# A change to a kernel

A Trainium2 kernel in Tile. Each change is traced through the code before it is run; then its result is given, and at the end why.

## The inputs

From the reference program:

~~~python
D_MODEL = 1024
BATCH = 1
SEQ = 512
DEPTH = 1
PLE_DIM = 256
D_FF = 4 * D_MODEL
EPS = 1e-6
RET_HEADS = 4
RET_DK = 128
RET_DV = 256
RET_CHUNK = 128
RET_QK = RET_HEADS * RET_DK
RET_V = RET_HEADS * RET_DV
ATT_PATTERNS = ((128, 1), (512, 4), (2048, 16))
N_GROUPS = len(ATT_PATTERNS)
ATT_HEADS = 4
ATT_HD = 128
ATT_W = ATT_HEADS * ATT_HD
ROPE_THETA = 10000.0
N_BRANCH = 2
IN_SIZES = (RET_QK, RET_QK, RET_V, RET_V,
            N_GROUPS * ATT_W, N_GROUPS * ATT_W, N_GROUPS * ATT_W,
            N_BRANCH * D_MODEL)
D_IN = int(sum(IN_SIZES))
IN_OFFSETS = tuple(int(o) for o in np.cumsum(IN_SIZES)[:-1])
kernel_name = "hybrid_gated_retention_dilated_attn_block"
_drawn_inputs = setup_inputs
def setup_inputs(seed: int = 0) -> dict:
    key = jax.random.key(seed)
    ks = jax.random.split(key, 20)
    f32 = jnp.float32
    def nrm(k, shape, scale):
        return jax.random.normal(k, shape, f32) * scale
    def gain(k, shape):
        return 1.0 + 0.02 * jax.random.normal(k, shape, f32)
    return {
        "x": nrm(ks[0], (BATCH, SEQ, D_MODEL), 1.0),
        "p": nrm(ks[1], (DEPTH, BATCH, SEQ, PLE_DIM), 1.0),
        "w_in": nrm(ks[2], (DEPTH, D_MODEL, D_IN), D_MODEL ** -0.5),
        "b_gate": nrm(ks[3], (DEPTH, N_BRANCH * D_MODEL), 0.01),
        "g_mix": gain(ks[4], (DEPTH, D_MODEL)),
        "q_gain": gain(ks[5], (DEPTH, N_GROUPS, ATT_HD)),
        "k_gain": gain(ks[6], (DEPTH, N_GROUPS, ATT_HD)),
        "ret_gn": gain(ks[7], (DEPTH, RET_V)),
        "w_ret_out": nrm(ks[8], (DEPTH, RET_V, D_MODEL), RET_V ** -0.5),
        "w_att_out": nrm(ks[9], (DEPTH, ATT_W, D_MODEL), ATT_W ** -0.5),
        "w_o": nrm(ks[10], (DEPTH, D_MODEL, D_MODEL), D_MODEL ** -0.5),
        "g_mlp": gain(ks[11], (DEPTH, D_MODEL)),
        "w_up": nrm(ks[12], (DEPTH, D_MODEL, D_FF), D_MODEL ** -0.5),
        "w_down": nrm(ks[13], (DEPTH, D_FF, D_MODEL), D_FF ** -0.5),
        "g_ple": gain(ks[14], (DEPTH, D_MODEL)),
        "w_ple_proj": nrm(ks[15], (DEPTH, PLE_DIM, D_MODEL), PLE_DIM ** -0.5),
        "w_ple_gate": nrm(ks[16], (DEPTH, D_MODEL, D_MODEL), D_MODEL ** -0.5),
    }
def setup_inputs(seed=0):
    import zlib
    import numpy as np
    out = dict(_drawn_inputs(seed))
    spreads = {}
    factors = {'b_gate': 28.29,
     'g_mix': 4.202,
     'q_gain': 39.781,
     'k_gain': 39.525,
     'ret_gn': 21.755,
     'g_mlp': 12.223,
     'g_ple': 200.0,
     'p': 8.0,
     'w_ple_proj': 8.0,
     'w_ple_gate': 8.0}
    for name, (base, spread) in spreads.items():
        noise = np.random.default_rng([zlib.crc32(name.encode()), seed]).standard_normal(out[name].shape)
        drawn = base * np.exp(spread * noise) if base else spread * noise
        out[name] = __import__('jax').numpy.asarray(drawn.astype(out[name].dtype))
    for name, factor in factors.items():
        out[name] = (out[name] * factor).astype(out[name].dtype)
    return out
~~~

## The kernel

This version passes the check below. Parts that the changes do not touch are left out, as marked.

~~~python
from contextlib import ExitStack
import numpy as np
import concourse.bacc as bacc
import concourse.bass as bass
import concourse.tile as tile
from concourse import mybir
from concourse.bass_utils import run_bass_kernel_spmd
from concourse.masks import make_identity
F32 = mybir.dt.float32
F32R = mybir.dt.float32r
AF = mybir.ActivationFunctionType
ALU = mybir.AluOpType
AX = mybir.AxisListType
P = 128
S = 512
D = 1024
NT = S // P
KD = D // P
DFF = 4 * D
NF = DFF // 512
H = 4
HD = 128
NG = 3
DIL = 4
EPS = 1e-6
SCALE = HD ** -0.5
NEG = -3.0e38
WARM = 10
GG = (2, 4)
RQ, RK, RV, RG = 0, 512, 1024, 2048
AQ, AK, AV = 3072, 4608, 6144
GR, GA = 7680, 8704
def shape_constants():
    f = np.float32
    pos = np.arange(S, dtype=f)
    lin = np.arange(64, dtype=f) * f(1 / 63)
    ret = (1 / (10000.0 ** lin.astype(np.float64)).astype(f)).astype(f)
    rope = np.power(10000.0, (-np.arange(0, HD, 2, dtype=f) / f(HD)).astype(np.float64)).astype(f)
    cst = np.zeros((2, S, 2, HD), f)
    for n, fr in enumerate((rope, ret)):
        ang = (pos[:, None] * fr[None]).astype(np.float64)
        c, s = np.cos(ang).astype(f), np.sin(ang).astype(f)
        cst[n, :, 0] = np.concatenate([c, c], 1)
        cst[n, :, 1] = np.concatenate([-s, s], 1)
    i, j = np.arange(P)[:, None], np.arange(P)[None]
    mask = np.full((P, 4 * P), NEG, f)
    mask[:, 0:P][j >= i] = 0.0
    mask[:, P : 2 * P][j <= i] = 0.0
    mask[:, 2 * P : 3 * P][j <= i] = 0.0
    mask[:, 3 * P :][(j <= i) & ((i - j) % 4 == 0)] = 0.0
    log_g = np.log1p(-np.exp2(-5.0 - np.arange(H, dtype=np.float64)))
    dec = np.zeros((P, 2 * H + 1, P), f)
    for h in range(H):
        dec[:, h] = np.where(i <= j, np.exp(log_g[h] * np.maximum(j - i, 0)) * HD ** -0.5, 0.0)
        dec[:, H + h] = np.exp(log_g[h] * (j + 1))
        dec[:, 2 * H, h] = np.exp(log_g[h] * (P - 1 - i[:, 0])) * HD ** -0.5
    return {"c_rot": cst.reshape(2 * S, 2 * HD), "c_mask": mask, "c_dec": dec.reshape(P, -1)}
CHUNK_DECAY = [float(np.exp(P * np.log1p(-np.exp2(-5.0 - h)))) for h in range(H)]
def R(ap):
    return ap.bitcast(F32R)
class Block:
    def __init__(self, ctx, tc, a):
        self.tc, self.nc, self.a = tc, tc.nc, a
        pool = lambda n, b, **k: ctx.enter_context(tc.tile_pool(name=n, bufs=b, **k))
        self.const = pool("const", 1)
        self.wraw = pool("wraw", 6)
# ... lines 67 to 69 left out
        self.tabp = pool("tabp", 4)
        self.sm = pool("sm", 8)
        self.psg = pool("psg", 4, space=bass.MemoryType.PSUM)
        self.psa = pool("psa", 4, space=bass.MemoryType.PSUM)
        self.dram = pool("dram", 1, space=bass.MemoryType.DRAM)
# ... lines 75 to 78 left out
        self.done = set()
        self.pinned = False
        self.hook = None
        self.plan, self.raws, self.loaded, self.used = [], [], [], 0
    def later(self, lag, fn, key=None):
        self.queue.append((self.clock + lag, fn, key))
    def pop(self, i):
        _, fn, key = self.queue.pop(i)
        fn()
        if key is not None:
            self.done.add(key)
    def tick(self):
        self.clock += 1
        for i, (ready, _, _) in enumerate(self.queue):
            if ready <= self.clock:
                self.pop(i)
                return
    def force(self, key):
        while key not in self.done:
            self.pop(0)
    def nm(self, s):
        self.n += 1
        return f"{s}{self.n}"
    def big(self, s="b"):
        return self.bigp.tile([P, 4, 512], F32, tag="big", name=self.nm(s))
    def tmp(self, s="t"):
        return self.tmpp.tile([P, 512], F32, tag="tmp", name=self.nm(s))
    def small(self, w, s="s"):
        return self.sm.tile([P, w], F32, tag=f"sm{w}", name=self.nm(s))
    def bank(self, s="pa"):
        return self.psa.tile([P, 512], F32, tag="psa", name=self.nm(s))
    def gbank(self, s="pg"):
        return self.psg.tile([P, 512], F32, tag="psg", name=self.nm(s))
    def evac(self, out, in_, scale=None):
# ... lines 113 to 119 left out
    AHEAD = 2
    def plan_rows(self, w, c0, nk, r0=0):
        for u in range(nk // 2):
            self.plan.append((w[r0 + 256 * u : r0 + 256 * (u + 1), c0 : c0 + 512], None))
    def plan_seven(self, w, r0):
# ... lines 125 to 136 left out
        for u in range(2):
            self.plan.append(((q(0, 0, u), q(0, 1, u)), None))
    def plan_cols(self, w, c0, nk):
        for u in range(nk // 4):
            self.plan.append((w[512 * u : 512 * (u + 1), c0 : c0 + 256], None))
    def fetch(self, n):
        while len(self.raws) < min(len(self.plan), n):
            src, g0 = self.plan[len(self.raws)]
            add = None
            if isinstance(src, tuple):
                src, add = src[0], src[1:]
            if src is None:
                self.raws.append((self.raws[add[0]][0], add[1]))
                continue
            raw = self.wraw.tile([P, 1024], F32, tag="raw", name=self.nm("raw"))
            k = src.shape[0] // P
            raw = raw.rearrange("p (k n) -> p k n", k=k)
            rows = lambda v: v.rearrange("(k p) n -> p k n", p=P)
            self.nc.sync.dma_start(raw, rows(src))
            if add is not None:
                g0 = self.wraw.tile([P, 1024], F32, tag="raw", name=self.nm("raw2")).rearrange("p (k n) -> p k n", k=k)
                self.nc.sync.dma_start(g0, rows(add[0]))
            self.raws.append((raw, g0))
    def ahead(self, n):
        while len(self.loaded) < min(len(self.plan), self.used + n):
            i = len(self.loaded)
            self.fetch(i + 1)
            raw, g0 = self.raws[i]
            src = self.plan[i][0]
            if isinstance(src, tuple) and src[0] is None:
                self.nc.vector.tensor_tensor(raw, raw, self.raws[g0][0], op=ALU.subtract)
                g0 = None
            elif isinstance(src, tuple):
                self.nc.vector.tensor_tensor(raw, raw, g0, op=ALU.add)
                g0 = None
            self.loaded.append(self.split_unit(raw, g0))
    def units(self, n):
        self.ahead(n + (0 if self.pinned else self.AHEAD))
        out = self.loaded[self.used : self.used + n]
        self.used += n
        return out
    def split_unit(self, raw, g0):
        nc = self.nc
        k = raw.shape[1]
        hi = self.wsp.tile([P, 1024], F32, tag="whi", name=self.nm("whi")).rearrange("p (k n) -> p k n", k=k)
        lo = self.wsp.tile([P, 1024], F32, tag="wlo", name=self.nm("wlo")).rearrange("p (k n) -> p k n", k=k)
        if g0 is None:
            for i in range(k) if self.pinned else [slice(0, k)]:
                if self.hook is not None:
                    self.hook(i)
                self.pin(nc.scalar.activation(R(hi[:, i]), raw[:, i], AF.Copy))
                nc.vector.tensor_tensor(R(lo[:, i]), raw[:, i], hi[:, i], op=ALU.subtract)
        else:
            for i in range(k):
                g = self.gcol[:, g0 + i : g0 + i + 1]
                self.pin(nc.scalar.activation(R(hi[:, i]), raw[:, i], AF.Copy, scale=g))
                nc.vector.scalar_tensor_tensor(R(lo[:, i]), raw[:, i], g, hi[:, i], op0=ALU.mult, op1=ALU.subtract)
        return R(hi), R(lo)
    def cols_gemm_halves(self, act, nk, consume, need):
        banks = [self.gbank() for _ in range(4)]
        nu = nk // 4
        us = self.units(2 * nu)
        for half in range(2):
# ... lines 200 to 202 left out
            for n in range(4):
# ... lines 204 to 211 left out
                if half == 1:
                    consume(n, banks[n])
    def mm3(self, ps, sh, sl, mh, ml, first, last, more=False):
        t = self.nc.tensor
        t.matmul(ps, sh, mh, start=first, stop=False, skip_group_check=more)
        t.matmul(ps, sh, ml, start=False, stop=False, skip_group_check=more)
        t.matmul(ps, sl, mh, start=False, stop=last, skip_group_check=more)
    def rows_gemm(self, act, nk, consume, perm=False, group=2, need=None, halves=False):
        banks = [None] * NT
        nu = nk // 2
        for u0 in range(0, nu, group):
            us = self.units(min(group, nu - u0))
            for t in range(NT):
                if need is not None:
                    need(t)
                if u0 == 0:
                    banks[t] = self.gbank()
                cols = [slice(0, 512)] if not (halves and t == NT - 1) else [slice(0, 256), slice(256, 512)]
                for c in cols:
                    if c.start:
                        banks[t] = self.gbank()
                    for u, (wh, wl) in enumerate(us):
                        for k in range(2):
                            kk = 2 * (u0 + u) + k
                            sh, sl = self.stat(act, kk, t, perm)
                            self.mm3(banks[t][:, c], sh, sl, wh[:, k, c], wl[:, k, c], kk == 0, kk == nk - 1)
                        if u0 + u < nu - 1:
                            self.tick()
                    if u0 + len(us) == nu:
                        if len(cols) > 1:
                            consume(t, banks[t], c)
                        else:
                            consume(t, banks[t])
                        self.tick()
# ... lines 246 to 251 left out
    def cols_gemm(self, act, nk, consume):
        banks = [self.gbank(), self.gbank()]
        nu = nk // 4
        us = self.units(nu)
        for n in range(2):
            for u, (wh, wl) in enumerate(us):
                for k in range(4):
# ... lines 259 to 265 left out
                    if k % 2:
                        self.tick()
    def pin(self, ins):
        if self.pinned:
            self.tc.keep_in_program_order(ins)
    def rstd(self, ss, w, count):
        v, r = self.small(w, "v"), self.small(w, "r")
        self.nc.vector.tensor_scalar(v, ss, 1.0 / count, EPS, op0=ALU.mult, op1=ALU.add)
        self.nc.gpsimd.tensor_tensor(r, v, self.mhalf[:, :w], op=ALU.pow)
        return r
    def split_T(self, src, t, gcol, c, dst):
        nc = self.nc
        for part in src:
            n = part.shape[1] // P
            ps = self.bank("pt")
            for k in range(n):
                nc.tensor.transpose(ps[:, k * P : (k + 1) * P], part[:, k * P : (k + 1) * P], self.ident)
            for k in range(n):
                if gcol is None:
                    break
                i, o = ps[:, k * P : (k + 1) * P], slice(t * P, (t + 1) * P)
                kk = c + k
                g = gcol(kk)
                hi, lo = dst[0][kk // 4][:, kk % 4, o], dst[1][kk // 4][:, kk % 4, o]
                nc.scalar.activation(R(hi), i, AF.Copy, scale=g)
                nc.vector.scalar_tensor_tensor(R(lo), i, g, hi, op0=ALU.mult, op1=ALU.subtract)
            if gcol is None:
                pv = ps.rearrange("p (k t) -> p k t", k=4)
                hi, lo = (d[c // 4][:, :, t * P : (t + 1) * P] for d in dst)
                self.pin(nc.scalar.activation(R(hi), pv, AF.Copy))
                nc.vector.tensor_tensor(R(lo), pv, hi, op=ALU.subtract)
            c += n
    def norm_T(self, x, t, goff, dst, key, lag):
        nc = self.nc
        ss = self.small(2, "ss")
        for h in range(2):
            j = self.tmp("j")
            self.pin(nc.scalar.activation(j, x[:, h * 512 : (h + 1) * 512], AF.Square, accum_out=ss[:, h : h + 1]))
        s1 = self.small(1, "s1")
        nc.vector.tensor_tensor(s1, ss[:, 0:1], ss[:, 1:2], op=ALU.add)
        r = self.rstd(s1, 1, D)
        for h in range(2):
            y = self.tmp("y")
            nc.vector.tensor_scalar(y, x[:, h * 512 : (h + 1) * 512], r, None, op0=ALU.mult)
            gain = None if goff is None else lambda k: self.gcol[:, goff + k : goff + k + 1]
            self.later(lag, lambda y=y, h=h: self.split_T([y], t, gain, 4 * h, dst), (key, t, h))
    def new_act(self, nbig, s):
        return ([self.big(s + "h") for _ in range(nbig)], [self.big(s + "l") for _ in range(nbig)])
    def setup(self):
        nc, a = self.nc, self.a
        self.gcol = self.const.tile([P, 48], F32, name="gcol")
        nc.sync.dma_start(self.gcol, a["vec_cols"])
        xr = [self.big("xr") for _ in range(2)]
        self.x_cols = [xr[k // 4][:, k % 4] for k in range(KD)]
        for u in range(KD // 2):
            src, _ = self.plan[u]
            raw = self.wraw.tile([P, 1024], F32, tag="raw", name=self.nm("raw")).rearrange("p (k n) -> p k n", k=2)
            for k in range(2):
                c = slice((2 * u + k) * P, (2 * u + k + 1) * P)
                nc.sync.dma_start(self.x_cols[2 * u + k], a["x_cols"][c])
                nc.sync.dma_start(raw[:, k], src[k * P : (k + 1) * P])
            self.raws.append((raw, None))
        self.x_tiles = []
        xb = [self.big("x") for _ in range(2)]
        for t in range(NT):
            v = xb[t // 2].rearrange("p (t c) n -> p t (c n)", t=2)[:, t % 2]
            nc.sync.dma_start(v, a["x"][0, t * P : (t + 1) * P])
            self.x_tiles.append(v)
        self.ident = self.const.tile([P, P], F32, name="ident")
        make_identity(nc, self.ident)
        warm = self.tmp("warm")
        nc.vector.memset(warm, 0.0)
        wb, wps = warm.bitcast(mybir.dt.bfloat16), self.bank("warm")
        for _ in range(WARM):
            nc.tensor.matmul(wps, wb[:, :P], wb[:, :512], start=True, stop=True)
        self.mhalf = self.const.tile([P, H], F32, name="mhalf")
        nc.gpsimd.memset(self.mhalf, -0.5)
    def load_tables(self):
# ... lines 344 to 349 left out
        mg = self.big("mg")
        self.mask = mg[:, 0]
        nc.sync.dma_start(self.mask, a["c_mask"])
        gv = mg.rearrange("p a b -> p (a b)")[:, 512:].rearrange("p (n w) -> p n w", n=4)
        for n, name in enumerate(("q_gain", "k_gain")):
            g = a[name][0]
            nc.sync.dma_start(gv[:, 2 * n], bass.AP(tensor=g.tensor, offset=g.offset, ap=[[0, P], [1, NG * HD]]))
            for half in range(2):
                nc.sync.dma_start(
                    gv[:, 2 * n + 1].rearrange("p (g e) -> p g e", g=NG)[:, :, half * 64 : half * 64 + 64],
                    bass.AP(tensor=g.tensor, offset=g.offset + 64 * (1 - half), ap=[[0, P], [HD, NG], [1, 64]]))
        self.gains = gv
    def first_panel(self, consume):
        nc = self.nc
# ... lines 364 to 370 left out
        self.pinned = True
# ... lines 372 to 375 left out
        self.pinned = False
        banks = [self.gbank() for _ in range(NT)]
        def part(t, k):
            wh, wl = us[k // 2]
            sh, sl = self.stat(self.hT, k, t, False)
            self.mm3(banks[t], sh, sl, wh[:, k % 2], wl[:, k % 2], k == 0, k == KD - 1)
        for k in range(KD // 2):
            for t in range(NT):
                part(t, k)
        self.token_factors()
        for t in range(NT):
            for k in range(KD // 2, KD):
                part(t, k)
            consume(t, banks[t])
            self.ahead(1 + t // 2)
            self.tick()
    def embed(self):
        nc = self.nc
        pT = self.big("pT")
        raw = self.big("praw")[:, 0:2]
        nc.sync.dma_start(raw, self.a["p_cols"].rearrange("(k p) t -> p k t", p=P))
        hi, lo = pT[:, 0:2], pT[:, 2:4]
        nc.scalar.activation(R(hi), raw, AF.Copy)
        nc.vector.tensor_tensor(R(lo), raw, hi, op=ALU.subtract)
        self.pp_dram = self.dram.tile([S, D], F32, name="pp_dram", tag="pp_dram")
        for half in range(2):
            def store(t, ps):
                o = self.tmp("pp")
                self.evac(o, ps)
                nc.sync.dma_start(self.pp_dram[t * P : (t + 1) * P, 512 * half : 512 * (half + 1)], o)
            self.rows_gemm(([hi], [lo]), 2, store)
    def token_factors(self):
        nc = self.nc
        ss = self.small(NT, "ss")
        for t in range(NT):
            j = self.big("j").rearrange("p a b -> p (a b)")[:, :D] if t == 0 else j
            nc.scalar.activation(j, self.x_tiles[t], AF.Square, accum_out=ss[:, t : t + 1])
        v = self.small(NT, "v")
        self.r = self.const.tile([P, NT], F32, name="r")
        nc.vector.tensor_scalar(v, ss, 1.0 / D, EPS, op0=ALU.mult, op1=ALU.add)
        nc.gpsimd.tensor_tensor(self.r, v, self.mhalf[:, :NT], op=ALU.pow)
        d = self.dram.tile([S, 1], F32, name="r_dram", tag="r_dram")
        nc.sync.dma_start(d.rearrange("(t p) c -> p (t c)", p=P), self.r)
        self.r_perm = self.const.tile([P, NT], F32, name="r_perm")
        nc.sync.dma_start(self.r_perm, d.rearrange("(l r) c -> l (r c)", r=DIL))
    def spread_factors(self):
        ps = self.bank("pc")
        for t in range(NT):
            self.nc.tensor.transpose(ps[:, t * P : (t + 1) * P], self.r[:, t : t + 1].to_broadcast([P, P]), self.ident)
        self.r_free = self.tabp.tile([P, S], F32, tag="tab", name="r_free")
        self.nc.scalar.activation(self.r_free, ps, AF.Copy)
    def rotate(self, zn, C, Sn):
        nc = self.nc
        t1, t2, o = self.tmp("ro"), self.tmp("ro"), self.tmp("ro")
        v4 = lambda ap: ap.rearrange("p (h e) -> p h e", h=H)
        bc = lambda ap, w: ap.unsqueeze(1).to_broadcast([P, H, w])
        nc.vector.tensor_tensor(v4(t1), v4(zn), bc(C, HD), op=ALU.mult)
        for half in range(2):
            o0, i0 = half * 64, 64 - half * 64
            nc.vector.tensor_tensor(v4(t2)[:, :, o0 : o0 + 64], v4(zn)[:, :, i0 : i0 + 64],
                                    bc(Sn[:, o0 : o0 + 64], 64), op=ALU.mult)
        nc.vector.tensor_tensor(o, t1, t2, op=ALU.add)
        return o
    def heads_T(self, rots, perm, lag):
        out = self.big("hT")
        def head(h):
# ... lines 442 to 451 left out
    def tables(self, g, n):
        C = self.tabp.tile([P, NT, HD], F32, tag="tab", name=self.nm("C"))
        Sn = self.tabp.tile([P, NT, HD], F32, tag="tab", name=self.nm("S"))
# ... lines 455 to 459 left out
    def att_proj(self, g, n):
        nc = self.nc
        lazy = g == 0 and n == 0
        tabs = [] if lazy else [self.tables(g, n)]
        rots = []
        def consume(t, ps):
            ss = self.small(H, "ss")
            j = self.tmp("j")
            zn = self.tmp("zn")
            nc.scalar.activation(zn, ps, AF.Copy, scale=self.r[:, t : t + 1])
            ps = zn
            for h in range(H):
                c = slice(h * HD, (h + 1) * HD)
                nc.scalar.activation(j[:, c], ps[:, c], AF.Square, accum_out=ss[:, h : h + 1])
            r = self.rstd(ss, H, HD)
            nc.vector.tensor_tensor(zn.rearrange("p (h e) -> p h e", h=H), zn.rearrange("p (h e) -> p h e", h=H),
                                    r.unsqueeze(2).to_broadcast([P, H, HD]), op=ALU.mult)
            if not tabs:
                tabs.append(self.tables(g, n))
            C, Sn = tabs[0]
            rots.append(self.rotate(zn, C[:, t], Sn[:, t]))
        if lazy:
            self.first_panel(consume)
        else:
            self.rows_gemm(self.hT, KD, consume)
        return self.heads_T(rots, g > 0, 12)
    def v_proj(self, perm):
        v = self.big("v")
        r = self.r_perm if perm else self.r
        self.rows_gemm(self.hT, KD, lambda t, ps: self.evac(v[:, t], ps, r[:, t : t + 1]), perm=perm)
        return v
# ... lines 491 to 504 left out
    def transpose4(self, e):
        ps = self.bank("pe")
        for k in range(4):
            self.nc.tensor.transpose(ps[:, k * P : (k + 1) * P], e[:, k * P : (k + 1) * P], self.ident)
        pT = self.tmp("pT")
        self.evac(pT, ps)
        return pT
    def attention(self, g):
        nc = self.nc
        qT = self.att_proj(g, 0)
        kT = self.att_proj(g, 1)
        v = self.v_proj(g > 0)
        oT = self.big("oT")
        st = self.const.tile([P, NT, 2, H], F32, name=f"st{g}")
        def scores(r):
# ... lines 520 to 559 left out
    def to_strided(self, st):
        nc = self.nc
        d = self.dram.tile([S, 2 * H], F32, name="st_dram", tag="st_dram")
        nc.sync.dma_start(d.rearrange("(a u) c -> u a c", u=P), st.rearrange("p a k h -> p a (k h)"))
        out = self.const.tile([P, NT, 2, H], F32, name="st0p")
        nc.sync.dma_start(out.rearrange("p r k h -> p (r k h)"), d.rearrange("(l r) c -> l (r c)", r=DIL))
        return out
    def merge(self, groups, oh, ol):
        nc = self.nc
        groups[0] = (groups[0][0], self.to_strided(groups[0][1]))
        t3 = lambda s: self.sm.tile([P, NT, H], F32, tag="sm16", name=self.nm(s))
# ... lines 571 to 591 left out
        cs = []
        for g in range(NG):
            c = t3("c")
            nc.vector.tensor_tensor(c, es[g], inv, op=ALU.mult)
            cs.append(c)
        accs = [None] * H
        nat = lambda ap: ap.rearrange("p (l r) -> p r l", r=DIL)
        def weigh(h, g):
            self.force(("att", g, NT - 1))
            ps = self.bank("pc")
            for r in range(DIL):
                nc.tensor.transpose(ps[:, r * P : (r + 1) * P],
                                    cs[g][:, r, h : h + 1].to_broadcast([P, P]), self.ident)
            t = self.tmp("mt")
            nc.vector.tensor_tensor(t, groups[g][0][:, h], ps, op=ALU.mult)
            if g == 0:
                accs[h] = t
                return
            n = self.tmp("mt")
            nc.vector.tensor_tensor(n, accs[h], t, op=ALU.add)
            accs[h] = n
            if g == NG - 1:
                av = n.rearrange("p (r l) -> p r l", r=DIL)
                nc.scalar.activation(R(nat(oh[:, h])), av, AF.Copy)
                nc.vector.tensor_tensor(R(nat(ol[:, h])), av, nat(oh[:, h]), op=ALU.subtract)
        for h in range(H):
            for g in range(NG):
                self.later(8, lambda h=h, g=g: weigh(h, g), ("O", h, g))
    def ret_proj(self, extra=None):
        rots = []
        def consume(t, ps):
            z = self.tmp("rz")
            self.nc.scalar.activation(z, ps, AF.Copy, scale=self.r[:, t : t + 1])
            rots.append(self.rotate(z, self.rc[:, 1, t, :HD], self.rc[:, 1, t, HD:]))
            if extra is not None:
                extra(t, rots[t])
        self.rows_gemm(self.hT, KD, consume)
        return self.heads_T(rots, False, 7)
    def retention(self):
        nc = self.nc
        v4 = lambda ap: ap.rearrange("p (h e) -> p h e", h=H)
        inner = self.tabp.tile([P, H, P], F32, tag="tab", name="inner")
        qdec = self.tabp.tile([P, H, P], F32, tag="tab", name="qdec")
        kdec = self.const.tile([P, H], F32, name="kdec")
# ... lines 636 to 639 left out
        def decayed(t, k):
            if t < NT - 1:
                nc.vector.tensor_tensor(v4(kd[:, t]), v4(k), kdec.unsqueeze(2).to_broadcast([P, H, HD]), op=ALU.mult)
# ... lines 643 to 649 left out
        A = ([], [])
        for pr in range(2):
            v = self.v_proj(False)
            G = self.big("G")
            def consume(t, ps):
                s = self.tmp("sg")
                r = self.r[:, t : t + 1]
                nc.scalar.activation(s, ps, AF.Sigmoid, scale=r)
                nc.vector.scalar_tensor_tensor(G[:, t], ps, r, s, op0=ALU.mult, op1=ALU.mult)
# ... lines 659 to 706 left out
    def mix(self, A, O):
        nc = self.nc
        mx = self.new_act(2, "m")
        self.spread_factors()
        for c in range(0, 4, 2):
            parts = {}
            for br, act, nk, bo in (("a", O, H, 40), ("r", A, KD, 32)):
                for cc in (c, c + 1):
                    sg = []
                    def gate(n, ps):
                        s = self.tmp("gs")
                        b = bo + 2 * cc + n
                        nc.vector.tensor_tensor(s, ps, self.r_free, op=ALU.mult)
                        nc.scalar.activation(s, s, AF.Sigmoid, bias=self.gcol[:, b : b + 1])
                        sg.append(s)
# ... lines 722 to 756 left out
        hi, lo, src = w(U[0][j]), w(U[1][j]), z[:, 1:8].rearrange("p a b -> p (a b)")
        nc.scalar.activation(R(hi), src, AF.Copy)
        nc.vector.tensor_tensor(R(lo), src, hi, op=ALU.subtract)
    def seven_gemm(self, U, xs, ready):
        nc = self.nc
        LEFT = {1: 3, 2: 4, 3: 0, 4: 6, 5: 1, 6: 5, 7: 2}
        banks = {}
        def product(m, bank, u, first, last):
            (wh, wl), = self.units(1)
            for p in range(2):
                if first:
                    banks[bank, p] = self.gbank() if m in (3, 4) else self.bank("pb")
                ps = banks[bank, p]
                for k in range(2):
                    kk = 2 * u + k
                    c = slice(LEFT[m] * 256 + p * P, LEFT[m] * 256 + (p + 1) * P)
                    sh, sl = (R(U[i][kk].rearrange("p a b -> p (a b)")[:, c]) for i in range(2))
                    self.mm3(ps, sh, sl, wh[:, k], wl[:, k], first and k == 0, last and k == 1, m != bank)
                self.tick()
        X = lambda i, j, p: xs[2 * i + p][:, 512 * j : 512 * (j + 1)]
        def acc(x, v, op=ALU.add):
            nc.vector.tensor_tensor(x, x, v, op=op)
        for u in range(2):
            for m in (4, 3, 5):
                product(m, m, u, u == 0, u == 1)
        m4 = []
        for p in range(2):
            t = self.tmp("m4")
            nc.scalar.activation(t, banks[4, p], AF.Copy)
            m4.append(t)
            acc(X(0, 1, p), banks[3, p])
            acc(X(0, 1, p), banks[5, p], ALU.subtract)
        for u in range(2):
            product(2, 4, u, False, u == 1)
        for p in range(2):
            acc(X(1, 0, p), banks[4, p])
            acc(X(1, 1, p), banks[4, p], ALU.subtract)
        for u in range(2):
            product(1, 1, u, u == 0, u == 1)
        for p in range(2):
            acc(m4[p], banks[1, p])
            acc(X(0, 0, p), m4[p])
            acc(X(1, 1, p), m4[p])
        for u in range(2):
            product(7, 5, u, False, u == 1)
        for p in range(2):
            acc(X(0, 0, p), banks[5, p])
            if ready is not None:
                ready(p)
        for u in range(2):
            product(6, 3, u, False, u == 1)
        for p in range(2):
            acc(X(1, 1, p), banks[3, p])
            if ready is not None:
                ready(2 + p)
    def tail(self, mx):
        nc, a = self.nc, self.a
        xb = [self.big("x1") for _ in range(2)]
        xs = [xb[t // 2].rearrange("p (t c) n -> p t (c n)", t=2)[:, t % 2] for t in range(NT)]
        for t in range(NT):
            nc.sync.dma_start(xs[t], a["x"][0, t * P : (t + 1) * P])
        def add(half):
            def f(t, ps):
                v = xs[t][:, half * 512 : (half + 1) * 512]
                nc.vector.tensor_tensor(v, v, ps, op=ALU.add)
            return f
        self.rows_gemm(mx, KD, add(0))
        h2 = self.new_act(2, "h2")
        def last(t, ps):
            add(1)(t, ps)
            self.norm_T(xs[t], t, 16, h2, "h2", 5)
        self.rows_gemm(mx, KD, last, group=4)
        h3 = None
        for f in range(NF // 2):
            U = [[self.big("uh") for _ in range(4)], [self.big("ul") for _ in range(4)]]
            Z = {}
            def act(b, j, ps):
                r = self.tmp("ur")
                nc.scalar.activation(r, ps, AF.Relu)
# ... lines 836 to 857 left out
            ready = None
            if f == NF // 2 - 1:
                h3 = self.new_act(2, "h3")
                ready = lambda t: self.norm_T(xs[t], t, 24, h3, "h3", 2 if t < 2 else 0)
            self.seven_gemm(U, xs, ready)
        out = self.a["out"][0]
        for half in range(2):
            def fin(t, ps, i=slice(0, 512)):
                s, o = self.tmp("fs"), self.tmp("fo")
                c = slice(half * 512 + i.start, half * 512 + i.stop)
                nc.scalar.activation(s[:, i], ps[:, i], AF.Sigmoid)
                nc.vector.tensor_tensor(o[:, i], s[:, i], pp[half][:, t, i], op=ALU.mult)
                nc.vector.tensor_tensor(s[:, i], o[:, i], xs[t][:, c], op=ALU.add)
                nc.sync.dma_start(out[t * P : (t + 1) * P, c], s[:, i])
            self.rows_gemm(h3, KD, fin, need=lambda t: self.force(("h3", t, 1)), group=GG[half], halves=half == 1)
    def make_plan(self):
        a, w = self.a, self.w_in
        for g in range(NG):
            for c in (AQ, AK, AV):
                self.plan_rows(w, c + 512 * g, KD)
            if g == 0:
                for half in range(2):
                    self.plan_rows(a["w_ple_proj"][0], 512 * half, 2)
        for c in (RQ, RK, RV, RG, RV + 512, RG + 512):
            self.plan_rows(w, c, KD)
        self.plan_mix()
        for half in range(2):
            self.plan_rows(a["w_o"][0], 512 * half, KD)
        for f in range(NF // 2):
            for jj in range(2):
                for b in range(2):
                    self.plan_cols(a["w_up"][0], 512 * (2 * f + b) + 256 * jj, KD)
            self.plan_seven(a["w_down"][0], 1024 * f)
        for half in range(2):
            self.plan_rows(a["w_ple_gate"][0], 512 * half, KD)
    def run(self):
        self.w_in = self.a["w_in"][0]
# ... lines 895 to 897 left out
        groups = []
# ... lines 899 to 904 left out
        A = self.retention()
        mx = self.mix(A, ([oh], [ol]))
        self.tail(mx)
        assert self.used == len(self.plan) and not self.queue
_INS = ["x", "w_in", "q_gain", "k_gain", "w_ret_out", "w_att_out", "w_o", "w_up", "w_down", "w_ple_proj", "w_ple_gate"]
def kernel(**inputs):
    nc = bacc.Bacc("TRN2", target_bir_lowering=False, num_devices=1, dynamic_dma_scratch_size=4096)
    data = {n: np.ascontiguousarray(inputs[n]) for n in _INS}
    data.update(shape_constants())
    data["x_cols"] = np.ascontiguousarray(inputs["x"][0].T)
    data["p_cols"] = np.ascontiguousarray(inputs["p"][0, 0].T)
    data["vec_cols"] = np.ascontiguousarray(np.concatenate(
        [inputs[n][0] for n in ("g_mix", "ret_gn", "g_mlp", "g_ple", "b_gate")]).reshape(-1, P).T)
    arrays, aps = {}, {}
    for n, v in data.items():
        arrays[f"in_{n}"] = v
        aps[n] = nc.dram_tensor(f"in_{n}", v.shape, mybir.dt.from_np(v.dtype), kind="ExternalInput").ap()
    aps["out"] = nc.dram_tensor("out_0", (1, S, D), F32, kind="ExternalOutput").ap()
    with tile.TileContext(nc) as tc:
        with ExitStack() as ctx:
            Block(ctx, tc, aps).run()
    r = run_bass_kernel_spmd(nc, [arrays], core_ids=[0])
    return r.results[0]["out_0"]
~~~

## The check

Each version is built for the chip and then run in the instruction-level simulator with its race detector on. The run must end, and the outputs must be finite and agree with the reference within bounds. A version can fail by a data race, a semaphore race, a deadlock, NaN or inf, wrong values, a read of memory that it has not written, or a refusal by the build. The simulator fills memory that was never written with NaN and refuses most reads of bytes that still belong to an earlier tile. Tile gives a tile its slot at its first write; tiles of one tag take their slots in the order in which the code first writes them, while other ready work may be reordered; a deadlock over slots is found when the kernel is built.

## Change 1, to the kernel above

~~~diff
--- before.py
+++ after.py
@@ -154,8 +154,7 @@
             rows = lambda v: v.rearrange("(k p) n -> p k n", p=P)
             self.nc.sync.dma_start(raw, rows(src))
             if add is not None:
-                g0 = self.wraw.tile([P, 1024], F32, tag="raw", name=self.nm("raw2")).rearrange("p (k n) -> p k n", k=k)
-                self.nc.sync.dma_start(g0, rows(add[0]))
+                self.nc.gpsimd.dma_start(raw, rows(add[0]), accum_op=ALU.add)
             self.raws.append((raw, g0))
     def ahead(self, n):
         while len(self.loaded) < min(len(self.plan), self.used + n):
@@ -165,9 +164,6 @@
             src = self.plan[i][0]
             if isinstance(src, tuple) and src[0] is None:
                 self.nc.vector.tensor_tensor(raw, raw, self.raws[g0][0], op=ALU.subtract)
-                g0 = None
-            elif isinstance(src, tuple):
-                self.nc.vector.tensor_tensor(raw, raw, g0, op=ALU.add)
                 g0 = None
             self.loaded.append(self.split_unit(raw, g0))
     def units(self, n):
@@ -223,7 +219,7 @@
             us = self.units(min(group, nu - u0))
             for t in range(NT):
                 if need is not None:
-                    need(t)
+                    need(t, u0)
                 if u0 == 0:
                     banks[t] = self.gbank()
                 cols = [slice(0, 512)] if not (halves and t == NT - 1) else [slice(0, 256), slice(256, 512)]
@@ -273,11 +269,11 @@
         self.nc.vector.tensor_scalar(v, ss, 1.0 / count, EPS, op0=ALU.mult, op1=ALU.add)
         self.nc.gpsimd.tensor_tensor(r, v, self.mhalf[:, :w], op=ALU.pow)
         return r
-    def split_T(self, src, t, gcol, c, dst):
+    def split_T(self, src, t, gcol, c, dst, bank=None):
         nc = self.nc
         for part in src:
             n = part.shape[1] // P
-            ps = self.bank("pt")
+            ps = (bank or self.bank)("pt")
             for k in range(n):
                 nc.tensor.transpose(ps[:, k * P : (k + 1) * P], part[:, k * P : (k + 1) * P], self.ident)
             for k in range(n):
@@ -309,12 +305,33 @@
             nc.vector.tensor_scalar(y, x[:, h * 512 : (h + 1) * 512], r, None, op0=ALU.mult)
             gain = None if goff is None else lambda k: self.gcol[:, goff + k : goff + k + 1]
             self.later(lag, lambda y=y, h=h: self.split_T([y], t, gain, 4 * h, dst), (key, t, h))
+    def gain_row(self, name):
+        out = []
+        for h in range(2):
+            g = self.a[name][0]
+            t = self.tabp.tile([P, 512], F32, tag="tab", name=self.nm("gr"))
+            self.nc.sync.dma_start(t, bass.AP(tensor=g.tensor, offset=g.offset + 512 * h, ap=[[0, P], [1, 512]]))
+            out.append(t)
+        return out
+    def gain_T(self, x, t, h, gain, dst, key, lag, bank=None):
+        y = self.tmp("y")
+        self.nc.vector.tensor_tensor(y, x[:, h * 512 : (h + 1) * 512], gain[h], op=ALU.mult)
+        self.later(lag, lambda: self.split_T([y], t, None, 4 * h, dst, bank), (key, t, h))
+    def mean_squares(self, x, v):
+        nc = self.nc
+        ss = self.small(2, "ss")
+        for h in range(2):
+            j = self.tmp("j")
+            nc.scalar.activation(j, x[:, h * 512 : (h + 1) * 512], AF.Square, accum_out=ss[:, h : h + 1])
+        s1 = self.small(1, "s1")
+        nc.vector.tensor_tensor(s1, ss[:, 0:1], ss[:, 1:2], op=ALU.add)
+        nc.vector.tensor_scalar(v, s1, 1.0 / D, EPS, op0=ALU.mult, op1=ALU.add)
     def new_act(self, nbig, s):
         return ([self.big(s + "h") for _ in range(nbig)], [self.big(s + "l") for _ in range(nbig)])
     def setup(self):
         nc, a = self.nc, self.a
-        self.gcol = self.const.tile([P, 48], F32, name="gcol")
-        nc.sync.dma_start(self.gcol, a["vec_cols"])
+        self.gcol = self.const.tile([P, 32], F32, name="gcol")
+        nc.scalar.dma_start(self.gcol, a["vec_cols"])
         xr = [self.big("xr") for _ in range(2)]
         self.x_cols = [xr[k // 4][:, k % 4] for k in range(KD)]
         for u in range(KD // 2):
@@ -331,10 +348,12 @@
             v = xb[t // 2].rearrange("p (t c) n -> p t (c n)", t=2)[:, t % 2]
             nc.sync.dma_start(v, a["x"][0, t * P : (t + 1) * P])
             self.x_tiles.append(v)
+        self.fetch(6)
         self.ident = self.const.tile([P, P], F32, name="ident")
         make_identity(nc, self.ident)
         warm = self.tmp("warm")
         nc.vector.memset(warm, 0.0)
+        nc.scalar.activation(warm[:, 500:501], warm[:, 501:502], AF.Copy)
         wb, wps = warm.bitcast(mybir.dt.bfloat16), self.bank("warm")
         for _ in range(WARM):
             nc.tensor.matmul(wps, wb[:, :P], wb[:, :512], start=True, stop=True)
@@ -351,13 +370,9 @@
         self.mask = mg[:, 0]
         nc.sync.dma_start(self.mask, a["c_mask"])
         gv = mg.rearrange("p a b -> p (a b)")[:, 512:].rearrange("p (n w) -> p n w", n=4)
-        for n, name in enumerate(("q_gain", "k_gain")):
-            g = a[name][0]
-            nc.sync.dma_start(gv[:, 2 * n], bass.AP(tensor=g.tensor, offset=g.offset, ap=[[0, P], [1, NG * HD]]))
-            for half in range(2):
-                nc.sync.dma_start(
-                    gv[:, 2 * n + 1].rearrange("p (g e) -> p g e", g=NG)[:, :, half * 64 : half * 64 + 64],
-                    bass.AP(tensor=g.tensor, offset=g.offset + 64 * (1 - half), ap=[[0, P], [HD, NG], [1, 64]]))
+        g = a["rot_gains"]
+        nc.sync.dma_start(mg.rearrange("p a b -> p (a b)")[:, 512:],
+                          bass.AP(tensor=g.tensor, offset=g.offset, ap=[[0, P], [1, 4 * NG * HD]]))
         self.gains = gv
     def first_panel(self, consume):
         nc = self.nc
@@ -382,21 +397,26 @@
         for k in range(KD // 2):
             for t in range(NT):
                 part(t, k)
+        self.pinned = True
         self.token_factors()
+        self.ahead(2)
+        self.pinned = False
         for t in range(NT):
             for k in range(KD // 2, KD):
                 part(t, k)
             consume(t, banks[t])
-            self.ahead(1 + t // 2)
             self.tick()
-    def embed(self):
-        nc = self.nc
-        pT = self.big("pT")
+    def embed_operands(self):
+        nc = self.nc
+        self.pT = pT = self.big("pT")
         raw = self.big("praw")[:, 0:2]
         nc.sync.dma_start(raw, self.a["p_cols"].rearrange("(k p) t -> p k t", p=P))
         hi, lo = pT[:, 0:2], pT[:, 2:4]
         nc.scalar.activation(R(hi), raw, AF.Copy)
         nc.vector.tensor_tensor(R(lo), raw, hi, op=ALU.subtract)
+    def embed(self):
+        nc = self.nc
+        hi, lo = self.pT[:, 0:2], self.pT[:, 2:4]
         self.pp_dram = self.dram.tile([S, D], F32, name="pp_dram", tag="pp_dram")
         for half in range(2):
             def store(t, ps):
@@ -409,21 +429,18 @@
         ss = self.small(NT, "ss")
         for t in range(NT):
             j = self.big("j").rearrange("p a b -> p (a b)")[:, :D] if t == 0 else j
-            nc.scalar.activation(j, self.x_tiles[t], AF.Square, accum_out=ss[:, t : t + 1])
+            self.pin(nc.scalar.activation(j, self.x_tiles[t], AF.Square, accum_out=ss[:, t : t + 1]))
         v = self.small(NT, "v")
         self.r = self.const.tile([P, NT], F32, name="r")
         nc.vector.tensor_scalar(v, ss, 1.0 / D, EPS, op0=ALU.mult, op1=ALU.add)
         nc.gpsimd.tensor_tensor(self.r, v, self.mhalf[:, :NT], op=ALU.pow)
-        d = self.dram.tile([S, 1], F32, name="r_dram", tag="r_dram")
+        d = self.r_dram = self.dram.tile([S, 1], F32, name="r_dram", tag="r_dram")
         nc.sync.dma_start(d.rearrange("(t p) c -> p (t c)", p=P), self.r)
         self.r_perm = self.const.tile([P, NT], F32, name="r_perm")
         nc.sync.dma_start(self.r_perm, d.rearrange("(l r) c -> l (r c)", r=DIL))
     def spread_factors(self):
-        ps = self.bank("pc")
-        for t in range(NT):
-            self.nc.tensor.transpose(ps[:, t * P : (t + 1) * P], self.r[:, t : t + 1].to_broadcast([P, P]), self.ident)
         self.r_free = self.tabp.tile([P, S], F32, tag="tab", name="r_free")
-        self.nc.scalar.activation(self.r_free, ps, AF.Copy)
+        self.nc.sync.dma_start(self.r_free, self.r_dram.rearrange("t c -> c t").to_broadcast([P, S]))
     def rotate(self, zn, C, Sn):
         nc = self.nc
         t1, t2, o = self.tmp("ro"), self.tmp("ro"), self.tmp("ro")
@@ -513,6 +530,8 @@
         nc = self.nc
         qT = self.att_proj(g, 0)
         kT = self.att_proj(g, 1)
+        if g == 0:
+            self.embed_operands()
         v = self.v_proj(g > 0)
         oT = self.big("oT")
         st = self.const.tile([P, NT, 2, H], F32, name=f"st{g}")
@@ -594,16 +613,24 @@
             c = t3("c")
             nc.vector.tensor_tensor(c, es[g], inv, op=ALU.mult)
             cs.append(c)
-        accs = [None] * H
+        wide = self.tmp("cw")[:, : NG * H * NT]
+        for g in range(NG):
+            nc.vector.tensor_copy(wide[:, g * H * NT : (g + 1) * H * NT].rearrange("p (h r) -> p r h", h=H), cs[g])
+        ps = self.bank("pc")
+        nc.tensor.transpose(ps[: NG * H * NT, :P], wide, self.ident)
+        turned = self.tmp("ct")[: NG * H * NT, :P]
+        nc.scalar.activation(turned, ps[: NG * H * NT, :P], AF.Copy)
+        cd = self.dram.tile([NG * H, S], F32, name="c_dram", tag="c_dram")
+        nc.sync.dma_start(cd.rearrange("a (r l) -> (a r) l", r=DIL), turned)
+        accs, spread = [None] * H, {}
         nat = lambda ap: ap.rearrange("p (l r) -> p r l", r=DIL)
+        def load(h, g):
+            c = spread[h, g] = self.tmp("cb")
+            nc.sync.dma_start(c, cd[g * H + h : g * H + h + 1].to_broadcast([P, S]))
         def weigh(h, g):
             self.force(("att", g, NT - 1))
-            ps = self.bank("pc")
-            for r in range(DIL):
-                nc.tensor.transpose(ps[:, r * P : (r + 1) * P],
-                                    cs[g][:, r, h : h + 1].to_broadcast([P, P]), self.ident)
             t = self.tmp("mt")
-            nc.vector.tensor_tensor(t, groups[g][0][:, h], ps, op=ALU.mult)
+            nc.vector.tensor_tensor(t, groups[g][0][:, h], spread.pop((h, g)), op=ALU.mult)
             if g == 0:
                 accs[h] = t
                 return
@@ -614,9 +641,16 @@
                 av = n.rearrange("p (r l) -> p r l", r=DIL)
                 nc.scalar.activation(R(nat(oh[:, h])), av, AF.Copy)
                 nc.vector.tensor_tensor(R(nat(ol[:, h])), av, nat(oh[:, h]), op=ALU.subtract)
-        for h in range(H):
-            for g in range(NG):
-                self.later(8, lambda h=h, g=g: weigh(h, g), ("O", h, g))
+        items = [(h, g) for h in range(H) for g in range(NG)]
+        for i, (h, g) in enumerate(items):
+            if i == 0:
+                for p in items[:3]:
+                    self.later(4, lambda p=p: load(*p))
+            def step(i=i, h=h, g=g):
+                weigh(h, g)
+                if i + 3 < len(items):
+                    load(*items[i + 3])
+            self.later(8, step, ("O", h, g))
     def ret_proj(self, extra=None):
         rots = []
         def consume(t, ps):
@@ -710,7 +744,7 @@
         self.spread_factors()
         for c in range(0, 4, 2):
             parts = {}
-            for br, act, nk, bo in (("a", O, H, 40), ("r", A, KD, 32)):
+            for br, act, nk, bo in (("a", O, H, 24), ("r", A, KD, 16)):
                 for cc in (c, c + 1):
                     sg = []
                     def gate(n, ps):
@@ -757,7 +791,7 @@
         hi, lo, src = w(U[0][j]), w(U[1][j]), z[:, 1:8].rearrange("p a b -> p (a b)")
         nc.scalar.activation(R(hi), src, AF.Copy)
         nc.vector.tensor_tensor(R(lo), src, hi, op=ALU.subtract)
-    def seven_gemm(self, U, xs, ready):
+    def seven_gemm(self, U, xs, f, ready):
         nc = self.nc
         LEFT = {1: 3, 2: 4, 3: 0, 4: 6, 5: 1, 6: 5, 7: 2}
         banks = {}
@@ -774,8 +808,13 @@
                     self.mm3(ps, sh, sl, wh[:, k], wl[:, k], first and k == 0, last and k == 1, m != bank)
                 self.tick()
         X = lambda i, j, p: xs[2 * i + p][:, 512 * j : 512 * (j + 1)]
-        def acc(x, v, op=ALU.add):
-            nc.vector.tensor_tensor(x, x, v, op=op)
+        def acc(i, j, p, v, sign=0):
+            t, x = 2 * i + p, X(i, j, p)
+            c = sign * NT + t
+            nc.vector.scalar_tensor_tensor(x, v, f[:, c : c + 1], x, op0=ALU.mult, op1=ALU.add)
+        def done(i, j, p):
+            if ready is not None:
+                ready(2 * i + p, j)
         for u in range(2):
             for m in (4, 3, 5):
                 product(m, m, u, u == 0, u == 1)
@@ -784,31 +823,31 @@
             t = self.tmp("m4")
             nc.scalar.activation(t, banks[4, p], AF.Copy)
             m4.append(t)
-            acc(X(0, 1, p), banks[3, p])
-            acc(X(0, 1, p), banks[5, p], ALU.subtract)
+            acc(0, 1, p, banks[3, p])
+            acc(0, 1, p, banks[5, p], 1)
+            done(0, 1, p)
         for u in range(2):
             product(2, 4, u, False, u == 1)
         for p in range(2):
-            acc(X(1, 0, p), banks[4, p])
-            acc(X(1, 1, p), banks[4, p], ALU.subtract)
+            acc(1, 0, p, banks[4, p])
+            done(1, 0, p)
+            acc(1, 1, p, banks[4, p], 1)
         for u in range(2):
             product(1, 1, u, u == 0, u == 1)
         for p in range(2):
-            acc(m4[p], banks[1, p])
-            acc(X(0, 0, p), m4[p])
-            acc(X(1, 1, p), m4[p])
+            nc.vector.tensor_tensor(m4[p], m4[p], banks[1, p], op=ALU.add)
+            acc(0, 0, p, m4[p])
+            acc(1, 1, p, m4[p])
         for u in range(2):
             product(7, 5, u, False, u == 1)
         for p in range(2):
-            acc(X(0, 0, p), banks[5, p])
-            if ready is not None:
-                ready(p)
+            acc(0, 0, p, banks[5, p])
+            done(0, 0, p)
         for u in range(2):
             product(6, 3, u, False, u == 1)
         for p in range(2):
-            acc(X(1, 1, p), banks[3, p])
-            if ready is not None:
-                ready(2 + p)
+            acc(1, 1, p, banks[3, p])
+            done(1, 1, p)
     def tail(self, mx):
         nc, a = self.nc, self.a
         xb = [self.big("x1") for _ in range(2)]
@@ -820,12 +859,22 @@
                 v = xs[t][:, half * 512 : (half + 1) * 512]
                 nc.vector.tensor_tensor(v, v, ps, op=ALU.add)
             return f
-        self.rows_gemm(mx, KD, add(0))
+        g2, g3 = self.gain_row("g_mlp"), self.gain_row("g_ple")
         h2 = self.new_act(2, "h2")
+        v2 = self.const.tile([P, NT], F32, name="v2")
+        f2 = self.const.tile([P, 2 * NT], F32, name="f2")
+        r3 = self.const.tile([P, NT], F32, name="r3")
+        def first(t, ps):
+            add(0)(t, ps)
+            self.gain_T(xs[t], t, 0, g2, h2, "h2", 5)
         def last(t, ps):
             add(1)(t, ps)
-            self.norm_T(xs[t], t, 16, h2, "h2", 5)
+            self.gain_T(xs[t], t, 1, g2, h2, "h2", 3)
+            self.mean_squares(xs[t], v2[:, t : t + 1])
+        self.rows_gemm(mx, KD, first)
         self.rows_gemm(mx, KD, last, group=4)
+        nc.vector.reciprocal(f2[:, :NT], v2)
+        nc.vector.tensor_scalar(f2[:, NT:], f2[:, :NT], -1.0, None, op0=ALU.mult)
         h3 = None
         for f in range(NF // 2):
             U = [[self.big("uh") for _ in range(4)], [self.big("ul") for _ in range(4)]]
@@ -858,18 +907,33 @@
             ready = None
             if f == NF // 2 - 1:
                 h3 = self.new_act(2, "h3")
-                ready = lambda t: self.norm_T(xs[t], t, 24, h3, "h3", 2 if t < 2 else 0)
-            self.seven_gemm(U, xs, ready)
+                halves = [0] * NT
+                def ready(t, j):
+                    late = (t < 2) == (j == 0)
+                    self.gain_T(xs[t], t, j, g3, h3, "h3", 0 if late else 3 - 2 * (t // 2),
+                                None if late else self.gbank)
+                    halves[t] += 1
+                    if halves[t] == 2:
+                        v = self.small(1, "v")
+                        self.mean_squares(xs[t], v)
+                        nc.gpsimd.tensor_tensor(r3[:, t : t + 1], v, self.mhalf[:, :1], op=ALU.pow)
+            if f == NF // 2 - 1:
+                order = self.tc.manual_schedule(engines={nc.scalar.engine, nc.vector.engine})
+                order.__enter__()
+            self.seven_gemm(U, xs, f2, ready)
         out = self.a["out"][0]
         for half in range(2):
+            def need(t, u0):
+                self.force(("h3", t, 0 if u0 < 2 and half == 0 else 1))
             def fin(t, ps, i=slice(0, 512)):
                 s, o = self.tmp("fs"), self.tmp("fo")
                 c = slice(half * 512 + i.start, half * 512 + i.stop)
-                nc.scalar.activation(s[:, i], ps[:, i], AF.Sigmoid)
+                nc.scalar.activation(s[:, i], ps[:, i], AF.Sigmoid, scale=r3[:, t : t + 1])
                 nc.vector.tensor_tensor(o[:, i], s[:, i], pp[half][:, t, i], op=ALU.mult)
                 nc.vector.tensor_tensor(s[:, i], o[:, i], xs[t][:, c], op=ALU.add)
                 nc.sync.dma_start(out[t * P : (t + 1) * P, c], s[:, i])
-            self.rows_gemm(h3, KD, fin, need=lambda t: self.force(("h3", t, 1)), group=GG[half], halves=half == 1)
+            self.rows_gemm(h3, KD, fin, need=need, group=GG[half], halves=half == 1)
+        order.__exit__(None, None, None)
     def make_plan(self):
         a, w = self.a, self.w_in
         for g in range(NG):
@@ -906,15 +970,20 @@
         mx = self.mix(A, ([oh], [ol]))
         self.tail(mx)
         assert self.used == len(self.plan) and not self.queue
-_INS = ["x", "w_in", "q_gain", "k_gain", "w_ret_out", "w_att_out", "w_o", "w_up", "w_down", "w_ple_proj", "w_ple_gate"]
+_INS = ["x", "w_in", "g_mlp", "g_ple", "w_ret_out", "w_att_out", "w_o", "w_up", "w_down", "w_ple_proj", "w_ple_gate"]
 def kernel(**inputs):
     nc = bacc.Bacc("TRN2", target_bir_lowering=False, num_devices=1, dynamic_dma_scratch_size=4096)
     data = {n: np.ascontiguousarray(inputs[n]) for n in _INS}
     data.update(shape_constants())
+    qk = []
+    for n in ("q_gain", "k_gain"):
+        g = inputs[n][0].reshape(NG, 2, HD // 2)
+        qk += [g.reshape(-1), g[:, ::-1].reshape(-1)]
+    data["rot_gains"] = np.ascontiguousarray(np.concatenate(qk)[None])
     data["x_cols"] = np.ascontiguousarray(inputs["x"][0].T)
     data["p_cols"] = np.ascontiguousarray(inputs["p"][0, 0].T)
     data["vec_cols"] = np.ascontiguousarray(np.concatenate(
-        [inputs[n][0] for n in ("g_mix", "ret_gn", "g_mlp", "g_ple", "b_gate")]).reshape(-1, P).T)
+        [inputs[n][0] for n in ("g_mix", "ret_gn", "b_gate")]).reshape(-1, P).T)
     arrays, aps = {}, {}
     for n, v in data.items():
         arrays[f"in_{n}"] = v
~~~

### Trace

1. The diff, in order.
- fetch/ahead: the second `raw` tile and the VectorE add become `nc.gpsimd.dma_start(raw, ..., accum_op=ALU.add)`.
- rows_gemm: `need(t, u0)`.
- split_T: optional `bank`, so `ps` may come from tag `psg`.
- New helpers: gain_row (tag `tab`), gain_T (tag `tmp`), mean_squares.
- setup: `gcol` has 32 columns and a scalar-queue DMA; `fetch(6)`; a one-column activation on `warm`.
- load_tables: one DMA from `rot_gains`.
- first_panel, embed_operands, token_factors: moved or pinned work; `r_dram` kept.
- spread_factors: a DRAM broadcast replaces transposes.
- merge: one transpose, a DRAM tile `c_dram`, broadcast loads `cb`.
- mix: bias columns 24 and 16.
- seven_gemm: `acc` scales by `f`; `done` calls `ready(t, j)` per half row.
- tail: normalisation deferred to `f2` and `r3`; `manual_schedule` on ScalarE and VectorE from the last seven_gemm to the end.
- kernel: new input lists.

2. Accumulating DMA. Both DMAs write `raw`, and the gpsimd one also reads it. The Trainium skill's DMA page says accumulation belongs to SWDGE and must wait for the earlier DMA's semaphore. Both name the same tile, so Tile's dependency tracking supplies that wait. The subtract units use `self.raws[g0][0]`, which no accumulating DMA touches. So those values match the old ones.

3. Columns. `vec_cols` holds g_mix (8), ret_gn (8), b_gate (16): 32 in all. b_gate moves from 32 to 16 and its second half from 40 to 24, matching `bo`. For `rot_gains`, each gain gives 384 plain and 384 half-swapped values, so 4 × 384 = 1536 fills `[:, 512:]` in the old order 2n, 2n+1.

4. spread_factors. The write `d.rearrange("(t p) c -> p (t c)")` puts r[p, t] at t·128+p. Reading that line into all partitions gives r_free[:, s] = r of token s, as the transposes did. `r_dram` is written in token_factors, long before mix.

5. merge. Column g·16 + h·4 + r of `wide` is cs[g][:, r, h]. The transpose maps [128, 48] to [48, 128]. Row (a·4 + r) of the `cd` view with a = g·4+h stores 128 values of l, so `c` at r·128+l equals cs[g][l, r, h], as the removed bank held. For the queue: three loads stand ahead of the twelve steps with a shorter lag, and step i loads item i+3. Step 0 finds loads 0 to 2 done; step 6 uses the load made by step 3; step 11 loads nothing. The `tmp` depth is left out, so its pressure cannot be summed.

6. Deferred normalisation. Relu squared of r·z is r²·relu(z)², and `reciprocal(f2[:, :NT], v2)` is r² per token. seven_gemm forms C from unscaled blocks, and each `acc` scales by the column of token tile t = 2i+p; `sign=1` picks columns 4 to 7, the negated copy. The sum m4+banks[1] stays unscaled until used. In fin, `scale=r3[:, t : t + 1]` is a per-partition operand for the sigmoid. The algebra holds. `stt` has one PSUM input, as the PSUM page of the Trainium skill requires.

7. `tab` slots. gain_row makes four tiles and the tag has 4 buffers. The tables, `inner`, `qdec` and `r_free` have their last uses before the tail, so these four fit.

8. PSUM in the last seven_gemm. Is there a `psg` slot for the early transposes? `banks[bank, p] = self.gbank() if m in (3, 4) else self.bank("pb")` takes four `psg` tiles: (4,0), (4,1), (3,0), (3,1). The pool is `pool("psg", 4, ...)`, so all four are occupied. Two `psa` tiles hold bank 5.

9. Lifetimes of those four. Bank 4 is accumulated again by `product(2, 4, ...)` and last read by `acc(1, 0, p, banks[4, p])` and `acc(1, 1, p, banks[4, p], 1)`. Bank 3 lives until `acc(1, 1, p, banks[3, p])` after product 6. So no `psg` slot is free until VectorE runs the first pair of bank-4 accs.

10. When do the early splits enter the code? After products 4, 3, 5 the calls `done(0, 1, p)` run for t = 0 and 1, j = 1. `late = (t < 2) == (j == 0)` is True == False, which is False. The lag is 3 − 2·0 = 3 and the bank is `self.gbank`. With the clock at C, both entries are ready at C+3. Product 2 ticks once per p: u=0 gives C+1 and C+2; u=1 gives C+3 and C+4. At C+3 the entry for t=0 is popped, at C+4 the entry for t=1. Both are traced before the loop holding `acc(1, 0, p, banks[4, p])`. Could a backlog delay them? The twelve ticks of products 4, 3, 5 come first and would drain up to twelve entries; what the left-out lines of tail queue is not shown.

11. What the popped split does. It asks `psg` for `pt`, a fifth live tile. TensorE's transpose cannot write until a slot is released. The ScalarE copy `R(hi)` and the VectorE subtract `R(lo)` read `pt`, and are traced before the bank-4 accs.

12. Does anything let VectorE pass that subtract? Without an order, the scheduler could run the accs of banks[4, 0] first, free a slot, and then do the transposes. But `order = self.tc.manual_schedule(engines={nc.scalar.engine, nc.vector.engine})` is entered just before `self.seven_gemm(U, xs, f2, ready)`. By its name it keeps VectorE in traced order. Then the chain is: the subtract for (t=0, j=1) waits for the transpose; the transpose waits for a `psg` slot; the first slot comes from banks[4, 0], after its accs; those accs stand behind the subtract on VectorE. That is a cycle.

13. The other early pair, (1, 0): lag 1, popped in product 1 after both reads of banks[4, p], so two `psg` slots are released by earlier VectorE work. It closes. The late pairs use `psa` with lag 0: after product 7, bank 1 and bank 5 p=0 have been read already. They close too.

14. need. For half 0 and u0 = 0 only ("h3", t, 0) is forced, covering k 0 to 3 (units 0 and 1); at u0 = 2 both halves are forced. GG = (2, 4) matches: the second half forces key 1 and key 0 is already done.

15. Weighing. Values, indices and DRAM round trips agree. The fault is the fifth `psg` tile requested with lag 3 while bank 4 still awaits VectorE work that the fixed order places later. It depends on manual_schedule holding traced order and on no backlog of two queue entries, neither printed in full. The forecast is a slot deadlock found when the kernel is built.

Verdict before the run: it deadlocks (chance of passing: 22 in 100).

### Result

The version deadlocked.

~~~text
DeadlockException: Deadlock detected!
Tile pt1516_7638 (needed by I-7639, InstMatmult from kernel.py::278) is waiting for a slot of tag 'psg' of pool 'psg' (bufs=4); all of that tag's slots are held by pg1487_7488, pg1488_7495, pg1492_7509, pg1493_7516.
Tile raw1568_7866 (needed by I-7867, InstDMACopy from kernel.py::155) is waiting for a slot of tag 'raw' of pool 'wraw' (bufs=6); all of that tag's slots are held by raw1520_7666, raw1527_7701, raw1530_7726, raw1533_7745, raw1548_7790, raw1553_7822.
If the tiles on a line above must be live at the same time, raise bufs= for their tag or give some of them another tag.
  line 992, in kernel: with tile.TileContext(nc) as tc:
~~~

## Trying a fix

Steps 8 to 12 found this fault. `pt1516_7638` is the fifth `psg` tile; `pg1487`, `pg1488` are bank 4 and `pg1492`, `pg1493` bank 3. The `raw1568_7866` line likely follows from the stall. The t < 2 early splits need `psa`, where two slots are free during product 2.

~~~diff
--- before.py
+++ after.py
@@ -912,5 +912,5 @@
                     late = (t < 2) == (j == 0)
                     self.gain_T(xs[t], t, j, g3, h3, "h3", 0 if late else 3 - 2 * (t // 2),
-                                None if late else self.gbank)
+                                None if late or t < 2 else self.gbank)
                     halves[t] += 1
                     if halves[t] == 2:
~~~

During product 2 only bank 5 holds `psa`, so both splits get slots, and their reads precede the bank-4 accs. Bank 1 then takes the slots they release. The t >= 2 early splits keep `psg`, after bank 4's reads. Unchanged lags keep `tmp` lifetimes as they were. A queue backlog pushing a split into product 1 would meet four live `psa` tiles. The hidden depths of `tmp` and the weight tiles, under the fixed order, are the remaining risk. Chance of passing: 80 in 100.

The patched version passed the check.

The run confirms that moving the t < 2 early splits to `psa` removes the cycle; it tried only the queue that this code builds, and nothing ran on a chip. The patch cures the fault. It gives up `psg` for that pair, so bank 1 may wait on the splits' reads. "would meet four live `psa` tiles" is too strong: at C+5 three are live, and four only from C+6. No other place needs mending.

## Why change 1 failed

The deciding rule, from the code and the message: the work that releases a slot must not be ordered behind work that needs that slot.

In the starting kernel `split_T` took only `psa` banks, so no split competed for `psg` with banks 3 and 4. None of the kernel's printed lines entered a `manual_schedule` either, so nothing printed held VectorE in code order.

On a chip. The build stops while the instructions are being ordered, so no program exists and nothing reaches a chip.

The trace in hindsight. Steps 8 to 12 decided it, and they hold. Step 12 rested on the name of `manual_schedule`, and step 10 left open a backlog of two entries; the message settles the slot wait, and the patched version, which changes only the bank of one pair, agrees with both. Step 2 (`plan_seven`), step 5 (`tmp` depth), step 6 (`act`) and step 7 (the last uses of `inner` and `qdec`) leaned on left-out lines; the patched version keeps those parts and passes. Step 13's close for the other early pair also stands: in the patched version that pair keeps lag 1 and `psg`, and is popped in product 1, after the bank-4 reads. The trace did not foresee the `raw` line.

To carry over. When queued work is given a bank from a full PSUM tag and the evacuating engines are held in code order, count ticks to see whether the work is traced before the reads that release that tag's slots.
